# A change to a kernel

A Trainium2 kernel in raw Bass. Each change is traced through the code before it is run; then its result is given, and at the end why.

## The inputs

From the reference program:

~~~python
D_MODEL = 1024
BATCH = 1
SEQ = 512
DEPTH = 1
MLA_HEADS = 8
MLA_NOPE = 64
MLA_ROPE = 32
MLA_V = 64
MLA_Q_LORA = 512
MLA_KV_LORA = 256
DIL_HEADS = 8
DIL_HEAD_DIM = 64
DIL_PATTERNS = ((128, 1), (512, 4), (2048, 16))
DIL_WIDTH = DIL_HEADS * DIL_HEAD_DIM
MIX_WIDTH = MLA_HEADS * MLA_V + DIL_WIDTH
IN_COLS = MLA_Q_LORA + MLA_KV_LORA + MLA_ROPE + 3 * DIL_WIDTH
SPLITS = (MLA_Q_LORA,
          MLA_Q_LORA + MLA_KV_LORA,
          MLA_Q_LORA + MLA_KV_LORA + MLA_ROPE,
          MLA_Q_LORA + MLA_KV_LORA + MLA_ROPE + DIL_WIDTH,
          MLA_Q_LORA + MLA_KV_LORA + MLA_ROPE + 2 * DIL_WIDTH)
D_FF = 2816
CONV_WIDTH = 3
ROPE_THETA = 10000.0
EPS = 1e-6
Q_BLOCK = 128
NEG_INF = -1e30
N_META = 16
SSM_WIDTH = 1024
SSM_GROUP = 16
SSM_GROUPS = SSM_WIDTH // SSM_GROUP
SSM_STATE = 64
DT_MIN = 1e-3
DT_MAX = 1e-1
HGRN_WIDTH = 1024
HGRN_HEAD_DIM = 128
HGRN_HEADS = HGRN_WIDTH // HGRN_HEAD_DIM
HGRN_CHUNK = 16
_drawn_inputs = setup_inputs
def setup_inputs(seed=0):
    out = dict(first_inputs(seed))
    for name, value in second_inputs(seed + 1).items():
        if name != "x":
            out[name + "_2"] = value
    return out
def setup_inputs(seed=0):
    import zlib
    import numpy as np
    out = dict(_drawn_inputs(seed))
    spreads = {}
    factors = {'g_mix_norm': 8.0,
     'g_q_lat': 8.0,
     'g_kv_lat': 8.0,
     'g_mla_q_nope': 8.0,
     'g_mla_q_pe': 8.0,
     'g_mla_k_nope': 8.0,
     'g_mla_k_pe': 8.0,
     'g_dil_q': 8.0,
     'g_dil_k': 8.0,
     'g_ffn_norm': 2.914,
     'b_conv': 7.138,
     'mix_norm_g_2': 3.794,
     'ssm_lambda_re_2': 64.0,
     'ssm_lambda_im_2': 26.2,
     'ssm_log_dt_2': 27.784,
     'ssm_b_re_2': 36.216,
     'ssm_b_im_2': 36.768,
     'ssm_c_re_2': 37.024,
     'ssm_c_im_2': 36.824,
     'hgrn_norm_g_2': 26.353,
     'ffn_norm_g_2': 12.32,
     'conv_b_2': 25.539,
     'final_norm_g_2': 8.117}
    for name, (base, spread) in spreads.items():
        noise = np.random.default_rng([zlib.crc32(name.encode()), seed]).standard_normal(out[name].shape)
        drawn = base * np.exp(spread * noise) if base else spread * noise
        out[name] = __import__('jax').numpy.asarray(drawn.astype(out[name].dtype))
    for name, factor in factors.items():
        out[name] = (out[name] * factor).astype(out[name].dtype)
    return out
~~~

## The kernel

This version passes the check below. Parts that the changes do not touch are left out, as marked.

~~~python
from contextlib import ExitStack
import numpy as np
import concourse.bass as bass
from concourse import mybir
ALU = mybir.AluOpType
ACT = mybir.ActivationFunctionType
F32 = mybir.dt.float32
F32R = mybir.dt.float32r
I32 = mybir.dt.int32
P = 128
D = 1024
KD = D // P
META = 16
SEQ = 512
T1, T2 = SEQ, META + SEQ
HT2 = T2 // 2
QB = SEQ // P
# ... lines 18 to 27 left out
HD = 64
RD = 32
# ... lines 30 to 36 left out
NADA = 15
RING = 2
# ... lines 39 to 48 left out
ROW, NROWS = {}, 0
for _n, _, _k in PARAMS:
    ROW[_n], NROWS = NROWS, NROWS + _k
for _n, _, _ in HEAD_PARAMS:
    ROW[_n], NROWS = NROWS, NROWS + 1
# ... lines 54 to 56 left out
    ident = np.eye(P)
    ones = np.ones((P, P))
    b64 = (p[:, None] // 64 == p[None] // 64) * 1.0
# ... lines 60 to 105 left out
    def gemm(self, name, n, dmas=1):
        self.unit0[name], self.job0[name] = len(self.free), len(self.full)
        for i in range(n):
            self.mark += 1
            self.loads.append(("w", len(self.free), dmas[i] if isinstance(dmas, list) else dmas))
            self.free.append(self.mark)
            self.full.append(self.mark)
    def shared(self, name, units, jobs, dmas=1):
        self.unit0[name], self.job0[name] = len(self.free), len(self.full)
        self.full += [self.mark + 1 + j for j in range(jobs)]
        self.mark += jobs
        for i in range(units):
            self.loads.append(("w", len(self.free), dmas[i] if isinstance(dmas, list) else dmas))
            self.free.append(self.mark)
    def ahead(self, job):
        if job == 0:
            return []
        lo, hi = self.full[job - 2] if job > 1 else 0, self.full[job - 1]
        return [u + NHL for u, f in enumerate(self.free) if lo < f <= hi and u + NHL < len(self.free)]
# ... lines 125 to 128 left out
        for n, (kind, i, d) in enumerate(self.loads):
# ... lines 130 to 132 left out
def make_plan():
    p = Plan()
# ... lines 135 to 144 stand in the diff
    p.shared("dv", 4, QB)
    p.gemm("wo", 8)
# ... lines 147 to 168 left out
def emit(nc, A, out):
# ... lines 170 to 172 left out
    with ctx:
        def sem(name):
            return ctx.enter_context(nc.semaphore(name))
        base = -(-nc.sbuf_base // 64) * 64
        end = nc.sbuf_usable_end
        def at(name, shape, off, dt=F32):
            n = 4 * int(np.prod(shape[1:]))
            assert base + off + n <= end, (name, base + off + n - end)
            return nc.alloc_sbuf_tensor_at(name, shape, dt, offset=base + off)
        cst = at("cst", [P, NCONST], 0)
        o = 4 * NCONST
        par = at("par", [P, 512], o)
        mod = at("mod", [P, 48], o + 2048)
        gsc = at("gsc", [P, 4, 8], o + 2240)
        csil = at("csil", [P, 8], o + 2368)
        small = at("small", [P, 64], o + 2400)
# ... lines 189 to 195 left out
        xT = at("xT", [P, KD, T2], o)
        o += 4 * KD * T2
        NZU = 3
        ZUO = o
        zu = at("zu", [P, NZU, T2], o)
        o += 4 * NZU * T2
        SQO = o
# ... lines 203 to 207 left out
        ZREG = o
# ... lines 209 to 213 left out
        FREE = o
        HT = at("HT", [P, 19, T1], FREE)
        xrow = at("xrow", [P, QB, D], FREE)
        adab = [at(f"adab{i}", [P, 4, 256], FREE + 16384 + 4096 * i) for i in range(NADA)]
        Vm = at("Vm", [P, QB, 512], FREE + 38912)
# ... lines 219 to 225 stand in the diff
        diag = at("diag", [P, QB, P], ZREG + 20480)
        LAT = FREE + 38912 + 16384
        lhi = at("lhi", [P, 6, T1], LAT, F32R)
# ... lines 229 to 242 stand in the diff
        cv = at("cv", [P, 2, 2, T2], FREE + 67584 + 4256)
# ... lines 244 to 251 left out
        TT = [at("TT0", [P, 2 * BP, P], MC + 9216), at("TT1", [P, 2 * BP, P], SQO)]
# ... lines 253 to 305 left out
        ps = ctx.enter_context(nc.psum_tensor("ps", [P, 8, 512], F32))
        def const(name, rows=P, n=P):
            return cst[0:rows, CONST[name]:CONST[name] + n]
# ... lines 309 to 314 left out
        def acc(n, T):
            s = 2 * (n % 2)
            return ps[:, s, 0:T] if T <= 512 else ps[:, s:s + 2, 0:HT2]
# ... lines 318 to 322 left out
        s_xin, s_cst, s_par, s_meta = sem("s_xin"), sem("s_cst"), sem("s_par"), sem("s_meta")
        bulk_in = [sem(f"bulk_in{i}") for i in range(8)]
        s_cst2, s_pos, s_c, acol_done = sem("s_cst2"), sem("s_pos"), sem("s_c"), sem("acol_done")
        xsq_done, diag_done, rs_mm = sem("xsq_done"), sem("diag_done"), sem("rs_mm")
# ... lines 327 to 331 left out
        ada_done, mod_mm, conv_mid = sem("ada_done"), sem("mod_mm"), sem("conv_mid")
        s_silu = sem("s_silu")
        prow_t, par_done = sem("prow_t"), sem("par_done")
        xt_mm, xt_done, meta_t, meta_done = sem("xt_mm"), sem("xt_done"), sem("meta_t"), sem("meta_done")
        sq_done, stat_mm, rs_done = sem("sq_done"), sem("stat_mm"), sem("rs_done")
        zu_done, zhi_done, zlo_done = sem("zu_done"), sem("zhi_done"), sem("zlo_done")
        a_link, v_link, p_link = sem("a_link"), sem("v_link"), sem("p_link")
        tab_ready, tab_done = sem("tab_ready"), sem("tab_done")
# ... lines 340 to 345 stand in the diff
        mixhi, mixlo = sem("mixhi"), sem("mixlo")
        mod_read = sem("mod_read")
# ... lines 348 to 404 left out
        def wait_residual(eng, name, n):
# ... lines 406 to 412 stand in the diff
            dict(src=lat_src, K=4, T=T1, gain=lambda k: col("g_ql", k), shift=None,
                 hi=lambda k: lhi[:, k, :], lo=lambda k: llo[:, k, :]),
            dict(src=lambda k: lat_src(4 + k), K=2, T=T1, gain=lambda k: col("g_kvl", k), shift=None,
# ... lines 416 to 424 left out
        nbase = [0]
        for s in NORMS:
            nbase.append(nbase[-1] + s["K"])
# ... lines 428 to 441 stand in the diff
        TILES = [0]
        for s in GROUPS:
            TILES.append(TILES[-1] + len(s["tiles"]))
        J, U = plan.job0, plan.unit0
        SCAN_STEPS = NC5 - 2
        TS2 = [0, P, 2 * P, 3 * P, T2 - P]
# ... lines 448 to 454 left out
        FFNS = [dict(T=T1, up="w_up", down="w_down", cw="cw", cb="cb", key="b1", g2=40),
                dict(T=T2, up="w_up_2", down="w_down_2", cw="cw2", cb="cb2", key="b2", g2=None)]
        ROTS = [(g, p) for g, s in enumerate(GROUPS) if s["rot"] for p in range(2)]
        def piece(g, p):
            t = GROUPS[g]["tiles"][2 * p:2 * p + 2]
# ... lines 460 to 462 left out
        block = ctx.enter_context(nc.Block())
# ... lines 464 to 542 left out
        def _(sp):
# ... lines 544 to 546 left out
            def ada_block(u):
                r, kind, half = u // 4, u // 2 % 2, u % 2
                c0 = D * (1 - kind) + 256 * r
                if u >= 8:
                    sp.wait_ge(bulk_in[u % 8], 16)
# ... lines 552 to 569 stand in the diff
            stream(sp, n, 8, lambda i, j: w_o[:, :, bass.ds(i * 4 * P + j * P, P)])
# ... lines 571 to 645 left out
        def _(act):
            link = Chain(act, a_link)
            def split_hi(u, i=None, step=4):
                slot, value = plan.landed[plan.w_load[u]]
                act.wait_ge(landed[slot], plus(value, i, 16 * step // NST))
                if u >= NHL:
                    act.wait_ge(marks, plus(plan.free[u - NHL], i, step))
                act.activation(whi[u % NHL][:], stage[slot][:], ACT.Copy).then_inc(hi_done, 1)
# ... lines 654 to 672 left out
            for name, src, k in PARAMS:
# ... lines 674 to 676 left out
                while done < k:
                    b, p0 = divmod(r0 + done, P)
                    m = min(k - done, P - p0)
                    act.dma_start(prow[p0:p0 + m, b, :], v[done:done + m, :]).then_inc(s_par, 16)
                    done += m
            act.wait_ge(prow_t, 1)
            act.activation(csil[:, :], ps[:, 2, 0:KD], ACT.Silu).then_inc(s_silu, 1)
            act.wait_ge(pads, 1)
            act.wait_ge(s_xin, 16 * QB)
            for t in range(QB):
# ... lines 687 to 699 stand in the diff
            def z_high(n, k):
                s, b = NORMS[n], nbase[n]
# ... lines 702 to 716 stand in the diff
                        act.wait_ge(ghead_done, g - 1)
                act.activation(sqg[g % 2][:, i, :], src, ACT.Square).then_inc(sq_done if g < 0 else gsq_done, 1)
                if g < 0:
                    act.activation(HT[:, t, :], src, ACT.Copy).then_inc(emptied[job % 2], 1)
                else:
                    gain = GROUPS[g]["gain"][i]
                    act.activation(HT[:, t, :], src, ACT.Identity, scale=col(gain), bias=0.0).then_inc(emptied[job % 2], 1)
            def lat_scale(n):
                s = NORMS[n]
                act.wait_ge(stat_mm, sbase[n + 1])
# ... lines 727 to 737 stand in the diff
            raw("kvl", 0)
            raw("kvl", 1)
# ... lines 740 to 746 left out
            for k in range(2):
                z_high(2, k)
# ... lines 749 to 769 stand in the diff
                n = J[name] + j
                ahead(name, j)
# ... lines 772 to 790 stand in the diff
# ... lines 791 to 795 left out
                    act.activation(PT[:, q % 2, 0, 0:w], ps[:, 4, 0:w], ACT.Copy).then_inc(at_pt[0], 1)
# ... lines 797 to 1038 left out
        def _(pe):
# ... lines 1040 to 1052 left out
            def gemm(name, j, x_hi, x_lo, T, ks=KD, i=None, fresh=None):
                n, u = J[name] + j, U[name] + j
                pe.wait_ge(split_done, plus(u + 1, i, 4))
                wait_emptied(pe, n, i)
                products(n, T, ks, lambda a, k: a[u % NHL][:, k * P:(k + 1) * P], x_hi, x_lo, fresh)\
                    .then_inc(marks, 1)
            def zx(part):
                return lambda k, a, b: part[:, k, a:b]
            pe.wait_ge(s_cst, 16)
            pe.wait_ge(s_c, 16)
            pe.transpose(ps[:, 2, 0:KD], crows[:, :], const("ident", KD, KD)).then_inc(prow_t, 1)
            pe.wait_ge(s_xin, 16 * QB)
            for k in range(KD):
                if k >= 2:
                    pe.wait_ge(xt_done, k - 1)
# ... lines 1068 to 1082 stand in the diff
                mm = pe.transpose(ps[:, 7, k * META:(k + 1) * META], metar[:, k * P:(k + 1) * P],
                                  const("ident", META, META))
            mm.then_inc(meta_t, 1)
            def norm_stats(n):
                s = NORMS[n]
                for k in range(s["K"]):
                    pe.wait_ge(sq_done, sbase[n] + k + 1)
                    for b, t0, t1 in halves(s["T"]):
                        mm = pe.matmul(ps[:, 4 + b, 0:t1 - t0], const("ones"), sq[:, (nbase[n] + k) % 2, t0:t1],
# ... lines 1092 to 1138 stand in the diff
                    out = ps[:, 2 * (n % 2), 0:512]
                    for k in range(ks):
                        uu, o = (U[name] + k // kw) % NHL, (k % kw) * 512
                        if j == 0 and k % kw == 0:
                            pe.wait_ge(split_done, U[name] + k // kw + 1)
                        for a, x in ((whi, xh), (wlo, xh), (whi, xl)):
# ... lines 1145 to 1150 stand in the diff
                if g == 0:
                    pe.wait_ge(s_cst2, 16)
                    pe.wait_ge(rs_done, 3)
                else:
                    pe.wait_ge(grs_done, g)
                for m in range(len(s["tiles"])):
                    mm = pe.matmul(ps[:, 4 + m, :], const(s["ones"]), sqg[g % 2][:, m, :], start=True, stop=True)
# ... lines 1158 to 1171 stand in the diff
                    mm = pe.matmul(ps[:, 1 + 2 * m, :], const("r%d" % GROUPS[g]["w"]), HT[:, t0 + m, :], start=True, stop=True)
                mm.then_inc(grot_mm, 1)
            lat = (zx(lhi), zx(llo))
            kvl = tuple((lambda k, a, b, q=q: q[:, 4 + k, a:b]) for q in (lhi, llo))
            def several(name, j, ks, x):
                n, u = J[name] + j, U[name]
                pe.wait_ge(split_done, u + 1)
                wait_emptied(pe, n)
                products(n, T1, ks, lambda a, k: a[u % NHL][:, (ks * j + k) * P:(ks * j + k + 1) * P], *x)\
# ... lines 1181 to 1186 stand in the diff
            z1("dq", 0)
# ... lines 1188 to 1223 stand in the diff
                    pe.wait_ge(at_mask, 2 * (q - 1))
# ... lines 1225 to 1261 left out
                mm.then_inc(at_o, 1)
# ... lines 1263 to 1268 stand in the diff
                if t >= 4:
                    values(t - 4)
                if 3 <= t < NS + 3:
                    turn(t - 3)
# ... lines 1273 to 1282 stand in the diff
                for kind, c, n in FFN_ORDER:
# ... lines 1284 to 1510 left out
        def _(dve):
            link = Chain(dve, v_link)
            def split_lo(u, i=None, step=4):
                dve.wait_ge(hi_done, plus(u + 1, i, step))
                dve.tensor_tensor(wlo[u % NHL][:], stage[plan.w_load[u] % NST][:], whi[u % NHL][:].bitcast(F32),
                                  ALU.subtract).then_inc(split_done, 1)
# ... lines 1517 to 1529 left out
                    dve.scalar_tensor_tensor(out=zu[:, (b + k) % NZU, 0:T], in0=s["src"](k), scalar=s["gain"](k),
                                             in1=rs[:, 0:T], op0=ALU.mult, op1=ALU.mult).then_inc(zu_done, 1)
# ... lines 1532 to 1539 left out
            def table(w):
# ... lines 1541 to 1546 left out
                link(dve.tensor_scalar(tab[:, 2 * w + 1, :], r, PI, -PI, ALU.min, ALU.max))
# ... lines 1548 to 1584 stand in the diff
                    k = 2 * r + i
# ... lines 1586 to 1591 stand in the diff
                    dve.wait_ge(zlo_done, b + k - NZU + 1)
                dve.scalar_tensor_tensor(out=zu[:, (b + k) % NZU, 0:s["T"]], in0=s["src"](k), scalar=s["gain"](k),
                                         in1=rs[:, 0:s["T"]], op0=ALU.mult, op1=ALU.mult).then_inc(zu_done, 1)
            def z_low(n, k):
                s, b = NORMS[n], nbase[n]
                dve.wait_ge(zhi_done, b + k + 1)
# ... lines 1598 to 1628 stand in the diff
            def ada(a):
                g, k = divmod(a, KD)
# ... lines 1631 to 1641 stand in the diff
                dve.tensor_tensor(mod[:, KD * g:KD * g + KD], ps[:, 3, 0:KD],
                                  par[:, ROW["b_ada"] + KD * g:ROW["b_ada"] + KD * g + KD], ALU.add).then_inc(mod_read, 1)
            def ahead(name, j):
                for u in plan.ahead(J[name] + j):
                    split_lo(u)
            def rotated(g, p):
                t0, n, w = piece(g, p)
# ... lines 1649 to 1651 left out
                for m in range(n):
                    ins = dve.tensor_tensor(rtp[:, m, :], ps[:, 1 + 2 * m, :], tab[:, w + 1, :], ALU.mult)
                ins.then_inc(gsin_done, 1)
                dve.wait_ge(gsin_done, i + 1)
                dve.wait_ge(gcos_done, i + 1)
                link(dve.tensor_tensor(HT[:, t0:t0 + n, :], HT[:, t0:t0 + n, :], rtp[:, 0:n, :], ALU.add))
            def scaled(g):
                s = GROUPS[g]
                n, t0 = len(s["tiles"]), s["tiles"][0]
# ... lines 1661 to 1734 stand in the diff
                scale = (HD + RD if kind == "mla" else HD) ** -0.5
# ... lines 1736 to 1738 left out
                dve.tensor_tensor_reduce(pb[:, q % 4, r, 0:w], ps[:, 2 * (q % 2) + r, 0:w],
# ... lines 1740 to 1745 stand in the diff
                if 1 <= t <= NS:
# ... lines 1747 to 1980 left out
                link(dve.tensor_tensor(dtmp[:, :, :], const("ident", SH, SH).unsqueeze(1).to_broadcast(shape),
                                       Dg[:, 8 * b:8 * b + 8].unsqueeze(2).to_broadcast(shape), ALU.mult))
# ... lines 1983 to 2154 left out
                dve.scalar_tensor_tensor(out=x, in0=x, scalar=NORMS[6]["gain"](k), in1=rs[:, 0:T1],
                                         op0=ALU.mult, op1=ALU.mult).then_inc(fin_done, 1)
        @block.gpsimd
        def _(pool):
            pool.dma_start(posi[:, :], A["positions"][0:1, :].to_broadcast([P, SEQ])).then_inc(s_pos, 16)
            pool.memset(small[:, 0:8], EPS).then_inc(pads, 1)
            for name, src, rep in HEAD_PARAMS:
                b, p0 = divmod(ROW[name], P)
                w = P // rep
                for r in range(rep):
                    pool.dma_start(prow[p0:p0 + 1, b, r * w:(r + 1) * w], A[src][0:1, :]).then_inc(s_par2, 16)
# ... lines 2166 to 2172 stand in the diff
                    pool.wait_ge(ada_done, a - 15 - RING)
                g, k = divmod(a, KD)
                pool.dma_start(ring[0 if g == 2 else 1][a % RING][:, :], w_ada[:, k, g * D:(g + 1) * D])\
                    .then_inc(ring_in[a % RING], 16)
            def cosines(g, p):
                t0, n, w = piece(g, p)
                pool.wait_ge(grot_mm, ROTS.index((g, p)) + 1)
# ... lines 2180 to 2195 stand in the diff
# ... lines 2196 to 2338 left out
~~~

## The check

Each version is built for the chip and then run in the instruction-level simulator with its race detector on. The run must end, and the outputs must be finite and agree with the reference within bounds. A version can fail by a data race, a semaphore race, a deadlock, NaN or inf, wrong values, a read of memory that it has not written, or a refusal by the build. The simulator fills memory that was never written with NaN and refuses most reads of bytes that still belong to an earlier tile. The race detector takes semaphore waits and drains, with what follows from them, as order. Queue order serves between TensorE's matmuls and transposes, except in the row-tile case below; on another engine it does not order a compute instruction's write after an earlier compute instruction's read, whatever the distance. It also counts as data races, when nothing orders them, two engines on one PSUM bank and 32-partition quadrant, reads included; two matmuls from different row tiles of one tiling mode into one bank and quadrant; and two Pool instructions in which different Q7 cores both read or both write the same 16 partitions, the cores being counted from each operand's start partition. A wait on an engine's compute instruction covers its earlier compute instructions. Most reads of SBUF or PSUM bytes last written under another tensor's name are refused, padding included.

## Change 1, to the kernel above

~~~diff
--- before.py
+++ after.py
@@ -135,10 +135,10 @@
     p.gemm("ql", 4)
     p.gemm("kvl", 2)
     p.gemm("dq", 4)
+    p.gemm("dk", 4)
+    p.shared("qp", 1, 2, 8)
     p.gemm("kpe", 1, 4)
-    p.shared("qp", 1, 2, 8)
     p.shared("kn", 1, 4, 8)
-    p.gemm("dk", 4)
     p.shared("qn01", 1, 2, 8)
     p.shared("qn23", 1, 2, 8)
     p.shared("mv", 1, QB, 2)
@@ -219,7 +219,6 @@
         Vd = at("Vd", [P, QB, 512], FREE + 38912 + 8192)
         sqg = [at("sqg0", [P, NLN, T1], FREE + 38912 + 8192), at("sqg1", [P, NLN, T1], FREE + 38912)]
         prow = at("prow", [P, NBLK, P], ZREG)
-        posi = at("posi", [P, T1], ZREG + 2048, I32)
         metar = at("metar", [META, D], ZREG + 8192)
         crows = at("crows", [KD, P], ZREG + 6144)
         xsq = at("xsq", [P, D], ZREG + 16384)
@@ -229,14 +228,15 @@
         llo = at("llo", [P, 6, T1], LAT + 12288, F32R)
         pb = at("pb", [P, 4, 2, T1], LAT)
         PT = at("PT", [P, 2, 2, T1], LAT + 16384)
-        posf = at("posf", [P, T1], ZREG + 4096)
-        angt = at("angt", [P, 2, T1], ZREG + 12288)
         TAB = LAT + 24576
         tab = at("tab", [P, 4, T1], TAB)
-        acol = [at(f"acol{i}", [P, 256], TAB + 8192 + 1024 * i) for i in range(8)]
-        asum = at("asum", [P, D], TAB + 8192)
+        acol = [at(f"acol{i}", [P, 256], TAB + 8192 + 1024 * i) for i in range(4)]
+        posi = at("posi", [P, T1], TAB + 12288, I32)
+        posf = at("posf", [P, T1], TAB + 14336)
+        angt = at("angt", [P, 2, T1], TAB + 8192)
+        asum = {g: at(f"asum{g}", [P, D], b) for g, b in ((2, TAB + 8192), (3, SQO), (4, TAB + 8192), (5, TAB + 12288))}
         rtp = at("rtp", [P, 2, T1], TAB + 8192 + 4096)
-        ring = [[at(f"ring{n}{i}", [P, D], b + 4096 * i) for i in range(RING)] for n, b in enumerate((FREE + 28672, ZUO))]
+        ring = [[at(f"ring{n}{i}", [P, D], b + 4096 * i) for i in range(RING)] for n, b in enumerate((FREE + 16384, ZUO))]
         ghi = [at(f"ghi{i}", [P, 8, T2], FREE + 16896 * i, F32R) for i in range(2)]
         glo = [at(f"glo{i}", [P, 8, T2], FREE + 33792 + 16896 * i, F32R) for i in range(2)]
         ub = at("ub", [P, 2, 2 + T2], FREE + 67584)
@@ -340,6 +340,7 @@
         gsq_done, gstat_mm, grs_done = sem("gsq_done"), sem("gstat_mm"), sem("grs_done")
         grot_mm, gcos_done, gsin_done, ghead_done = (sem("grot_mm"), sem("gcos_done"),
                                                               sem("gsin_done"), sem("ghead_done"))
+        gln_done = sem("gln_done")
         at_s, at_mask, at_exp, at_t, at_o = sem("at_s"), sem("at_mask"), sem("at_exp"), sem("at_t"), sem("at_o")
         at_pt = [sem("at_pt0"), sem("at_pt1")]
         at_rec, at_p = sem("at_rec"), sem("at_p")
@@ -406,7 +407,7 @@
             wait_job_out(eng, J[name] + n - 2)
             wait_job_out(eng, J[name] + n - 1)
         def lat_src(k):
-            return HT[:, 8 + k, :]
+            return HT[:, (14, 15, 16, 17, 12, 13)[k], :]
         NORMS = [
             dict(src=lambda k: tok(xT, k, T1), K=8, T=T1, gain=lambda k: gsc[:, 0, k:k + 1],
                  shift=lambda k: mod[:, k:k + 1], hi=lambda k: zhi[:, k, 0:T1], lo=lambda k: zlo[:, k, 0:T1]),
@@ -428,14 +429,14 @@
         sbase = [max(b - KD, 0) for b in nbase]
         GROUPS = [
             dict(tiles=[0, 1, 2, 3], gain=["gdq"] * 4, ones="b64", w=64, rot=True),
+            dict(tiles=[4, 5, 6, 7], gain=["gdk"] * 4, ones="b64", w=64, rot=True),
             dict(tiles=[16, 17, 18], gain=["gqp", "gqp", "gkp"], ones="b32", w=32, rot=True),
             dict(tiles=[12, 13, 14, 15], gain=["gkn"] * 4, ones="b64", w=64, rot=False),
-            dict(tiles=[4, 5, 6, 7], gain=["gdk"] * 4, ones="b64", w=64, rot=True),
             dict(tiles=[8, 9, 10, 11], gain=["gqn"] * 4, ones="b64", w=64, rot=False),
         ]
         RAW = {}
-        for name, n, t0, g, i0 in (("ql", 4, 8, -2, 0), ("kvl", 2, 12, -1, 0), ("dq", 4, 0, 0, 0), ("kpe", 1, 18, 1, 2),
-                                   ("qp", 2, 16, 1, 0), ("kn", 4, 12, 2, 0), ("dk", 4, 4, 3, 0), ("qn01", 2, 8, 4, 0),
+        for name, n, t0, g, i0 in (("ql", 4, 14, -2, 0), ("kvl", 2, 12, -1, 0), ("dq", 4, 0, 0, 0), ("dk", 4, 4, 1, 0),
+                                   ("qp", 2, 16, 2, 0), ("kpe", 1, 18, 2, 2), ("kn", 4, 12, 3, 0), ("qn01", 2, 8, 4, 0),
                                    ("qn23", 2, 10, 4, 2)):
             for j in range(n):
                 RAW[plan.job0[name] + j] = (t0 + j, g, i0 + j)
@@ -552,18 +553,22 @@
                 if u >= NADA:
                     sp.wait_ge(acol_done, 1)
                 sp.dma_start(adab[u % NADA][:, :, :], w_ada[:, 4 * half:4 * half + 4, c0:c0 + 256]).then_inc(bulk_in[u % 8], 16)
+            for u in range(4):
+                ada_block(u)
             load_unit(sp, 0, unit_views("ql", 0))
             load_unit(sp, 1, unit_views("ql", 1))
-            for u in range(8):
+            for u in range(4, 8):
                 ada_block(u)
             load_unit(sp, 2, unit_views("ql", 2))
+            for u in range(8, 12):
+                ada_block(u)
             load_unit(sp, 3, unit_views("ql", 3))
-            for u in range(8, 16):
+            for u in range(12, 16):
                 ada_block(u)
             sp.dma_start(cst[:, 3 * P:], A["consts"][:, 3 * P:]).then_inc(s_cst2, 16)
             n = 4
-            for name, count in (("kvl", 2), ("dq", 4), ("kpe", 1), ("qp", 1), ("kn", 1), ("dk", 4), ("qn01", 1),
-                                ("qn23", 1), ("mv", 1), ("dv", 4)):
+            for name, count in (("kvl", 2), ("dq", 4), ("dk", 4), ("qp", 1), ("kpe", 1), ("kn", 1), ("qn01", 1), ("qn23", 1),
+                                ("mv", 1), ("dv", 4)):
                 for j in range(count):
                     load_unit(sp, n, unit_views(name, j))
                     n += 1
@@ -687,13 +692,11 @@
                 link(act.activation(xsq[:, :], xrow[:, t, :], ACT.Square, accum_out=small[:, 48 + t:49 + t]))
             link(act.activation(small[:, 52:56], small[:, 48:52], ACT.Ln, scale=1.0 / D, bias=small[:, 0:1]))
             act.activation(small[:, 56:60], small[:, 52:56], ACT.Exp, scale=-0.5).then_inc(xsq_done, 1)
-            for k in range(KD):
-                act.wait_ge(xt_mm, k + 1)
-                act.activation(xT[:, k, META:T2], ps[:, 5 + k % 2, :], ACT.Copy).then_inc(xt_done, 1)
+            split_hi(0)
+            split_hi(1)
             act.wait_ge(rs_mm, 1)
             act.activation(rs[:, 0:T1], ps[:, 3, :], ACT.Copy).then_inc(rs_done, 1)
-            for u in range(4):
-                split_hi(u)
+            split_hi(2)
             def ahead(name, j):
                 for u in plan.ahead(J[name] + j):
                     split_hi(u)
@@ -702,15 +705,21 @@
                 act.wait_ge(zu_done, b + k + 1)
                 act.activation(s["hi"](k), zu[:, (b + k) % NZU, 0:s["T"]], ACT.Identity,
                                bias=s["shift"](k) if s["shift"] else 0.0).then_inc(zhi_done, 1)
-            for k in range(KD):
+            z_high(0, 0)
+            z_high(0, 1)
+            split_hi(3)
+            for k in range(2, KD):
                 z_high(0, k)
-            def raw(name, j):
+            def raw(name, j, split=True):
                 job = J[name] + j
                 t, g, i = RAW[job]
-                ahead(name, j)
+                if split:
+                    ahead(name, j)
                 act.wait_ge(marks, plan.full[job])
-                src = ps[:, (0, 2, 1, 3)[j], :] if name == "ql" else acc(job, T1)
-                if i == 0 or name == "kpe":
+                src = ps[:, 1, :] if (name, j) == ("ql", 2) else acc(job, T1)
+                if name[0:2] == "qn" and j == 0:
+                    act.wait_ge(ada_done, KD - 1 if name == "qn01" else KD)
+                if i == 0:
                     if g in (0, 1):
                         act.wait_ge(stat_mm, sbase[g + 2])
                     elif g >= 2:
@@ -727,11 +736,15 @@
                 act.wait_ge(zu_done, nbase[n])
                 link(act.activation(rs[:, 0:T1], ps[:, 3 + n, :], ACT.Ln, scale=1.0 / (s["K"] * P), bias=small[:, 0:1]))
                 act.activation(rs[:, 0:T1], rs[:, 0:T1], ACT.Exp, scale=-0.5).then_inc(rs_done, 1)
-            def group_scale(g):
+            def group_log(g):
                 s = GROUPS[g]
                 n = len(s["tiles"])
                 act.wait_ge(gstat_mm, g + 1)
-                link(act.activation(sqg[g % 2][:, 0:n, :], ps[:, 4:4 + n, :], ACT.Ln, scale=1.0 / s["w"], bias=small[:, 0:1]))
+                act.activation(sqg[g % 2][:, 0:n, :], ps[:, 4:4 + n, :], ACT.Ln, scale=1.0 / s["w"], bias=small[:, 0:1])\
+                    .then_inc(gln_done, 1)
+            def group_exp(g):
+                n = len(GROUPS[g]["tiles"])
+                act.wait_ge(gln_done, g + 1)
                 act.activation(sqg[g % 2][:, 0:n, :], sqg[g % 2][:, 0:n, :], ACT.Exp, scale=-0.5).then_inc(grs_done, 1)
             for j in range(4):
                 raw("ql", j)
@@ -749,21 +762,28 @@
             raw("dq", 3)
             act.wait_ge(tab_ready, 2)
             act.activation(tab[:, :, :], tab[:, :, :], ACT.Sin).then_inc(tab_done, 1)
-            raw("kpe", 0)
-            group_scale(0)
-            for j in range(2):
-                raw("qp", j)
-            for j in range(4):
-                raw("kn", j)
-            group_scale(1)
             raw("dk", 0)
             raw("dk", 1)
+            group_log(0)
             raw("dk", 2)
-            group_scale(2)
+            group_exp(0)
             raw("dk", 3)
+            raw("qp", 0)
+            ahead("kpe", 0)
+            group_log(1)
+            raw("qp", 1)
+            group_exp(1)
+            raw("kpe", 0, False)
+            raw("kn", 0)
+            raw("kn", 1)
+            group_log(2)
+            raw("kn", 2)
+            group_exp(2)
+            raw("kn", 3)
             raw("qn01", 0)
-            group_scale(3)
+            group_log(3)
             raw("qn01", 1)
+            group_exp(3)
             raw("qn23", 0)
             raw("qn23", 1)
             def value_out(name, j, V):
@@ -772,19 +792,22 @@
                 act.wait_ge(ghead_done, 4 if name == "mv" else 5)
                 act.wait_ge(marks, plan.full[n])
                 act.activation(V[:, j, :], acc(n, T1), ACT.Copy).then_inc(emptied[n % 2], 1)
-            for j in range(QB):
-                value_out("mv", j, Vm)
-            group_scale(4)
+            value_out("mv", 0, Vm)
+            value_out("mv", 1, Vm)
+            group_log(4)
+            value_out("mv", 2, Vm)
+            group_exp(4)
+            value_out("mv", 3, Vm)
             for j in range(QB):
                 value_out("dv", j, Vd)
-            for u in range(U["wo"], U["wo"] + 3):
-                split_hi(u)
             def exps(t, r):
                 w = (STEPS[t][2] + 1) * P
                 act.wait_ge(at_mask, 2 * t + r + 1)
                 act.activation(pb[:, t % 4, r, 0:w], pb[:, t % 4, r, 0:w], ACT.Exp, bias=least(t, r), scale=-1.0,
                                accum_out=total(t, r)).then_inc(at_exp, 1)
             for t in range(NS + 5):
+                if 6 <= t < 9:
+                    split_hi(U["wo"] + t - 6)
                 if t < NS:
                     exps(t, 0)
                 if 3 <= t < NS + 3:
@@ -1068,15 +1091,11 @@
                 for t in range(QB):
                     mm = pe.transpose(ps[:, 5 + k % 2, t * P:(t + 1) * P], xrow[:, t, k * P:(k + 1) * P], const("ident"))
                 mm.then_inc(xt_mm, 1)
-            pe.wait_ge(diag_done, 1)
-            for t in range(QB):
-                mm = pe.matmul(ps[:, 3, t * P:(t + 1) * P], const("ones"), diag[:, t, :], start=True, stop=True)
-            mm.then_inc(rs_mm, 1)
             pe.wait_ge(s_par, 16 * n_par)
             pe.wait_ge(s_par2, 16 * n_par2)
             for b in range(NBLK):
                 r = min(P, NROWS - b * P)
-                mm = pe.transpose(ps[:, 4, b * P:b * P + r], prow[0:r, b, :], const("ident", r, r))
+                mm = pe.transpose(ps[:, 1, b * P:b * P + r], prow[0:r, b, :], const("ident", r, r))
             mm.then_inc(prow_t, 1)
             pe.wait_ge(s_meta, 16)
             for k in range(KD):
@@ -1092,47 +1111,56 @@
                                        start=k == 0, stop=k == s["K"] - 1)
                     mm.then_inc(stat_mm, 1)
             def block_sums(r):
-                pe.wait_ge(acol_done, 2 * r + 2)
-                if r == 0:
-                    pe.wait_ge(par_done, 1)
                 if r in (1, 2):
                     pe.wait_ge(xt_done, KD)
                 if r == 3:
                     pe.wait_ge(meta_done, 1)
+                pe.wait_ge(acol_done, 2 * r + 2)
                 for kind in range(2):
+                    u = 4 * r + 2 * kind + 1
+                    pe.wait_ge(bulk_in[u % 8], 16 * (u // 8 + 1))
                     for i in range(2):
-                        mm = pe.matmul(ps[:, 4 + r, 2 * i + kind:2 * i + kind + 1], acol[2 * r + kind][:, i * P:(i + 1) * P],
-                                       const("ones", n=1), start=True, stop=True)
+                        o = ps[:, 4 + r, 2 * i + kind:2 * i + kind + 1]
+                        for k in range(4):
+                            pe.matmul(o, adab[u % NADA][:, k, i * P:(i + 1) * P], csil[:, 4 + k:5 + k], start=k == 0, stop=False)
+                        mm = pe.matmul(o, acol[2 * (r % 2) + kind][:, i * P:(i + 1) * P], const("ones", n=1),
+                                       start=False, stop=True)
                 mm.then_inc(mod_mm, 1)
             def first_products(k):
                 pe.wait_ge(zlo_done, k + 1)
-                for j in range(4):
+                for j in range(3):
                     if k == 0:
                         pe.wait_ge(split_done, j + 1)
                     for a, x in ((whi, zhi), (whi, zlo), (wlo, zhi)):
-                        mm = pe.matmul(ps[:, (0, 2, 1, 3)[j], :], a[j][:, k * P:(k + 1) * P], x[:, k, 0:T1],
+                        mm = pe.matmul(ps[:, (0, 2, 1)[j], :], a[j][:, k * P:(k + 1) * P], x[:, k, 0:T1],
                                        start=(k == 0 and a is whi and x is zhi), stop=(k == KD - 1 and a is wlo))
                     if k == KD - 1:
                         mm.then_inc(marks, 1)
             block_sums(0)
+            pe.wait_ge(diag_done, 1)
+            for t in range(QB):
+                mm = pe.matmul(ps[:, 3, t * P:(t + 1) * P], const("ones"), diag[:, t, :], start=True, stop=True)
+            mm.then_inc(rs_mm, 1)
             block_sums(1)
             for k in range(KD):
                 first_products(k)
-                if k in (0, 3):
-                    block_sums(2 + k // 3)
+                if k in (1, 3):
+                    block_sums(2 + k // 2)
             def ada_sums(g):
                 pe.wait_ge(ada_done, KD * (g - 1))
                 if g > 2:
                     pe.wait_ge(mod_read, g - 2)
+                else:
+                    pe.wait_ge(gsin_done, len(ROTS))
                 for k in range(KD):
-                    mm = pe.matmul(ps[:, 3, k:k + 1], asum[:, k * P:(k + 1) * P], const("ones", n=1), start=True, stop=True)
+                    mm = pe.matmul(ps[:, 3, k:k + 1], asum[g][:, k * P:(k + 1) * P], const("ones", n=1), start=True, stop=True)
                 mm.then_inc(mod_mm, 1)
             def lat_stats(n):
                 for k in range(NORMS[n]["K"]):
                     pe.wait_ge(sq_done, sbase[n] + k + 1)
                     pe.matmul(ps[:, 3 + n, :], const("ones"), sqg[n - 1][:, k, :], start=k == 0,
                               stop=k == NORMS[n]["K"] - 1).then_inc(stat_mm, 1)
-            def tokens_out(name, units, jobs, xh, xl, ks, kw, starts=TS2):
+            def tokens_out(name, units, jobs, xh, xl, ks, kw, starts=TS2, at={}):
                 for j in range(jobs):
                     n = J[name] + j
                     wait_emptied(pe, n)
@@ -1145,6 +1173,8 @@
                             mm = pe.matmul(out, x(k, starts[j], starts[j] + P), a[uu][:, o:o + 512],
                                            start=(k == 0 and a is whi and x is xh), stop=(k == ks - 1 and x is xl))
                     mm.then_inc(marks, 1)
+                    if j in at:
+                        group_stats(at[j])
             def group_stats(g):
                 s = GROUPS[g]
                 pe.wait_ge(gsq_done, TILES[g + 1])
@@ -1158,14 +1188,11 @@
                 mm.then_inc(gstat_mm, 1)
             def group_rot(g, p):
                 t0, n, _ = piece(g, p)
-                last = {0: J["dq"] + 3, 1: J["qp"] + 1, 3: J["dk"] + 3}[g]
+                last = [J["dq"] + 3, J["dk"] + 3, J["qp"] + 1][g] if (g, p) != (2, 1) else J["kpe"]
                 wait_job_out(pe, last)
                 wait_job_out(pe, last - 1)
                 if g == 0 and p == 0:
                     pe.wait_ge(s_cst2, 16)
-                    pe.wait_ge(mod_read, 1)
-                elif (g, p) == (3, 0):
-                    pe.wait_ge(mod_read, 2)
                 if (g, p) != (0, 0):
                     pe.wait_ge(gsin_done, ROTS.index((g, p)))
                 for m in range(n):
@@ -1181,6 +1208,7 @@
                     .then_inc(marks, 1)
             def z1(name, j):
                 gemm(name, j, zx(zhi), zx(zlo), T1)
+            z1("ql", 3)
             z1("kvl", 0)
             lat_stats(1)
             z1("kvl", 1)
@@ -1188,36 +1216,36 @@
             lat_stats(2)
             for j in range(1, 4):
                 z1("dq", j)
-            ada_sums(2)
-            z1("kpe", 0)
+            z1("dk", 0)
             group_rot(0, 0)
+            z1("dk", 1)
             group_stats(0)
+            group_rot(0, 1)
+            z1("dk", 2)
+            z1("dk", 3)
             pe.wait_ge(zlo_done, nbase[3])
             several("qp", 0, 4, lat)
-            group_rot(0, 1)
+            group_rot(1, 0)
+            group_stats(1)
             several("qp", 1, 4, lat)
-            for j in range(4):
-                several("kn", j, 2, kvl)
-                if j == 1:
-                    group_rot(1, 0)
-            group_stats(1)
             group_rot(1, 1)
-            z1("dk", 0)
-            z1("dk", 1)
-            z1("dk", 2)
+            z1("kpe", 0)
+            several("kn", 0, 2, kvl)
+            group_rot(2, 0)
+            several("kn", 1, 2, kvl)
             group_stats(2)
-            z1("dk", 3)
-            ada_sums(3)
+            several("kn", 2, 2, kvl)
+            group_rot(2, 1)
+            several("kn", 3, 2, kvl)
             several("qn01", 0, 4, lat)
-            group_rot(3, 0)
             group_stats(3)
             several("qn01", 1, 4, lat)
-            group_rot(3, 1)
             several("qn23", 0, 4, lat)
             several("qn23", 1, 4, lat)
-            tokens_out("mv", 1, QB, *kvl, 2, 2)
-            group_stats(4)
+            ada_sums(2)
+            tokens_out("mv", 1, QB, *kvl, 2, 2, at={1: 4})
             tokens_out("dv", 4, QB, zx(zhi), zx(zlo), KD, 2)
+            ada_sums(3)
             def scores(q):
                 kind, hp, i = STEPS[q]
                 if q >= 2:
@@ -1263,6 +1291,7 @@
             pe.wait_ge(ghead_done, 5)
             wait_job_out(pe, J["dv"] + 2)
             wait_job_out(pe, J["dv"] + 3)
+            pe.wait_ge(mod_read, 2)
             for t in range(NS + 4):
                 if t < NS:
                     scores(t)
@@ -1273,10 +1302,10 @@
             pe.wait_ge(mixlo, 8)
             for j in range(8):
                 gemm("wo", j, zx(mhi), zx(mlo), T1)
-                if j == 4:
+                if j == 6:
                     ada_sums(4)
+            norm_stats(3)
             ada_sums(5)
-            norm_stats(3)
             def ffn(b):
                 f = FFNS[b]
                 T = f["T"]
@@ -1548,37 +1577,24 @@
                 link(dve.tensor_scalar(t, r, np.pi / 2, -2 * np.pi, ALU.is_gt, ALU.mult))
                 link(dve.scalar_tensor_tensor(out=a, in0=r, scalar=np.pi / 2, in1=t, op0=ALU.add, op1=ALU.add))
                 dve.tensor_scalar(a, a, PI, -PI, ALU.min, ALU.max).then_inc(tab_ready, 1)
-            dve.wait_ge(s_cst, 16)
-            dve.wait_ge(s_pos, 16)
-            link(dve.tensor_copy(posf[:, :], posi[:, :]))
-            for w in range(2):
-                table(w)
-            dve.wait_ge(xsq_done, 1)
-            for t in range(QB):
-                ins = dve.tensor_scalar(diag[:, t, :], const("ident"), small[:, 56 + t:57 + t], None, ALU.mult)
-            ins.then_inc(diag_done, 1)
-            dve.wait_ge(prow_t, 2)
-            dve.tensor_copy(par[:, 0:NROWS], ps[:, 4, 0:NROWS]).then_inc(par_done, 1)
-            dve.wait_ge(par_done, 1)
-            link(dve.tensor_scalar(mod[:, 8:16], par[:, ROW["b_ada"] + 8:ROW["b_ada"] + 16], 1.0, None, ALU.add))
-            dve.wait_ge(meta_t, 1)
-            dve.tensor_copy(xT[:, :, 0:META], ps[:, 7, 0:KD * META].rearrange("p (k t) -> p k t", k=KD))\
-               .then_inc(meta_done, 1)
+            def column(r, kind, k):
+                o = acol[2 * (r % 2) + kind][:, :]
+                u = 4 * r + 2 * kind
+                if k == 0:
+                    dve.wait_ge(bulk_in[u % 8], 16 * (u // 8 + 1))
+                    if r >= 2:
+                        dve.wait_ge(mod_mm, r - 1)
+                w, c = adab[u % NADA][:, k, :], csil[:, k:k + 1]
+                if k == 0:
+                    link(dve.tensor_scalar(o, w, c, None, ALU.mult))
+                elif k < 3:
+                    link(dve.scalar_tensor_tensor(out=o, in0=w, scalar=c, in1=o, op0=ALU.mult, op1=ALU.add))
+                else:
+                    dve.scalar_tensor_tensor(out=o, in0=w, scalar=c, in1=o, op0=ALU.mult, op1=ALU.add).then_inc(acol_done, 1)
             def block(r):
                 for kind in range(2):
-                    o = acol[2 * r + kind][:, :]
-                    for half in range(2):
-                        u = 4 * r + 2 * kind + half
-                        dve.wait_ge(bulk_in[u % 8], 16 * (u // 8 + 1))
-                        for kk in range(4):
-                            w, c = adab[u % NADA][:, kk, :], csil[:, 4 * half + kk:4 * half + kk + 1]
-                            if half + kk == 0:
-                                link(dve.tensor_scalar(o, w, c, None, ALU.mult))
-                            elif 4 * half + kk < KD - 1:
-                                link(dve.scalar_tensor_tensor(out=o, in0=w, scalar=c, in1=o, op0=ALU.mult, op1=ALU.add))
-                            else:
-                                dve.scalar_tensor_tensor(out=o, in0=w, scalar=c, in1=o, op0=ALU.mult, op1=ALU.add)\
-                                    .then_inc(acol_done, 1)
+                    for k in range(4):
+                        column(r, kind, k)
             def modulation(r):
                 dve.wait_ge(mod_mm, r + 1)
                 for i in range(2):
@@ -1586,6 +1602,23 @@
                     link(dve.scalar_tensor_tensor(out=gsc[:, 0, k:k + 1], in0=ps[:, 4 + r, 2 * i:2 * i + 1],
                                                   scalar=mod[:, 8 + k:9 + k], in1=col("g_mix", k), op0=ALU.add, op1=ALU.mult))
                     link(dve.tensor_tensor(mod[:, k:k + 1], ps[:, 4 + r, 2 * i + 1:2 * i + 2], col("b_ada", k), ALU.add))
+            dve.wait_ge(s_silu, 1)
+            for k in range(KD):
+                dve.wait_ge(xt_mm, k + 1)
+                dve.tensor_copy(xT[:, k, META:T2], ps[:, 5 + k % 2, :]).then_inc(xt_done, 1)
+                column(0, k // 4, k % 4)
+            dve.wait_ge(s_cst, 16)
+            dve.wait_ge(xsq_done, 1)
+            for t in range(QB):
+                ins = dve.tensor_scalar(diag[:, t, :], const("ident"), small[:, 56 + t:57 + t], None, ALU.mult)
+            ins.then_inc(diag_done, 1)
+            dve.wait_ge(prow_t, 2)
+            dve.tensor_copy(par[:, 0:NROWS], ps[:, 1, 0:NROWS]).then_inc(par_done, 1)
+            dve.wait_ge(par_done, 1)
+            link(dve.tensor_scalar(mod[:, 8:16], par[:, ROW["b_ada"] + 8:ROW["b_ada"] + 16], 1.0, None, ALU.add))
+            dve.wait_ge(meta_t, 1)
+            dve.tensor_copy(xT[:, :, 0:META], ps[:, 7, 0:KD * META].rearrange("p (k t) -> p k t", k=KD))\
+               .then_inc(meta_done, 1)
             def z_unit(n, k):
                 s, b = NORMS[n], nbase[n]
                 if b + k >= NZU:
@@ -1598,31 +1631,31 @@
                 dve.scalar_tensor_tensor(out=s["lo"](k), in0=zu[:, (b + k) % NZU, 0:s["T"]],
                                          scalar=s["shift"](k) if s["shift"] else 0.0, in1=s["hi"](k).bitcast(F32),
                                          op0=ALU.add, op1=ALU.subtract).then_inc(zlo_done, 1)
-            dve.wait_ge(s_silu, 1)
-            block(0)
+            split_lo(0)
+            split_lo(1)
             block(1)
-            for u in range(4):
-                split_lo(u)
             dve.wait_ge(rs_done, 1)
             modulation(0)
+            split_lo(2)
             z_unit(0, 0)
             z_unit(0, 1)
             z_low(0, 0)
+            z_low(0, 1)
             block(2)
             modulation(1)
             z_unit(0, 2)
-            z_low(0, 1)
             z_unit(0, 3)
             z_low(0, 2)
+            z_low(0, 3)
             block(3)
             modulation(2)
             z_unit(0, 4)
-            z_low(0, 3)
             z_unit(0, 5)
             z_low(0, 4)
+            z_low(0, 5)
+            split_lo(3)
             modulation(3)
             z_unit(0, 6)
-            z_low(0, 5)
             z_unit(0, 7)
             z_low(0, 6)
             z_low(0, 7)
@@ -1631,11 +1664,11 @@
                 w = ring[0 if g == 2 else 1][a % RING]
                 dve.wait_ge(ring_in[a % RING], 16 * ((a - 16) // RING + 1))
                 if k == 0:
-                    dve.wait_ge(mod_mm, g + 2)
-                    dve.tensor_scalar(asum[:, :], w[:, :], csil[:, k:k + 1], None, ALU.mult).then_inc(ada_done, 1)
+                    dve.wait_ge(mod_mm, 4 if g < 4 else 5)
+                    dve.tensor_scalar(asum[g][:, :], w[:, :], csil[:, k:k + 1], None, ALU.mult).then_inc(ada_done, 1)
                 else:
                     dve.wait_ge(ada_done, a - 16)
-                    dve.scalar_tensor_tensor(out=asum[:, :], in0=w[:, :], scalar=csil[:, k:k + 1], in1=asum[:, :],
+                    dve.scalar_tensor_tensor(out=asum[g][:, :], in0=w[:, :], scalar=csil[:, k:k + 1], in1=asum[g][:, :],
                                              op0=ALU.mult, op1=ALU.add).then_inc(ada_done, 1)
             def read_mod(g):
                 dve.wait_ge(mod_mm, g + 3)
@@ -1661,74 +1694,74 @@
                 dve.wait_ge(grs_done, g + 1)
                 dve.tensor_tensor(HT[:, t0:t0 + n, :], HT[:, t0:t0 + n, :], sqg[g % 2][:, 0:n, :], ALU.mult)\
                    .then_inc(ghead_done, 1)
-            for j in range(1, 4):
-                ahead("ql", j)
+            ahead("ql", 1)
+            dve.wait_ge(s_pos, 16)
+            link(dve.tensor_copy(posf[:, :], posi[:, :]))
+            table(0)
+            ahead("ql", 2)
+            ahead("ql", 3)
+            table(1)
             ahead("kvl", 0)
             ada(16)
             ahead("kvl", 1)
-            ada(17)
+            dve.wait_ge(rs_done, 2)
             ahead("dq", 0)
-            dve.wait_ge(rs_done, 2)
             for k in range(4):
                 z_unit(1, k)
                 if k:
                     z_low(1, k - 1)
             z_low(1, 3)
             ahead("dq", 1)
-            ada(18)
-            ada(19)
+            ada(17)
             ahead("dq", 2)
             dve.wait_ge(rs_done, 3)
             z_unit(2, 0)
             z_unit(2, 1)
             z_low(2, 0)
             z_low(2, 1)
+            ada(18)
+            ahead("dq", 3)
+            ada(19)
             ada(20)
+            ahead("dk", 0)
+            rotated(0, 0)
+            ahead("dk", 1)
+            rotated(0, 1)
+            ahead("dk", 2)
+            scaled(0)
+            ahead("dk", 3)
             ada(21)
-            ahead("dq", 3)
-            ada(22)
-            ada(23)
+            ahead("qp", 0)
+            rotated(1, 0)
             ahead("kpe", 0)
-            read_mod(2)
-            ahead("qp", 0)
-            rotated(0, 0)
             ahead("qp", 1)
-            rotated(0, 1)
-            scaled(0)
-            for j in range(4):
-                ahead("kn", j)
-            rotated(1, 0)
-            ahead("dk", 0)
             rotated(1, 1)
             scaled(1)
-            ahead("dk", 1)
-            ada(24)
-            ada(25)
-            ahead("dk", 2)
-            ada(26)
-            ada(27)
-            ahead("dk", 3)
-            ada(28)
-            ada(29)
+            ada(22)
+            ahead("kn", 0)
+            rotated(2, 0)
+            ahead("kn", 1)
+            ahead("kn", 2)
+            rotated(2, 1)
             scaled(2)
+            ahead("kn", 3)
             ahead("qn01", 0)
-            ada(30)
-            ada(31)
+            ada(23)
             ahead("qn01", 1)
-            read_mod(3)
-            rotated(3, 0)
+            scaled(3)
             ahead("qn23", 0)
-            rotated(3, 1)
-            scaled(3)
             ahead("qn23", 1)
+            read_mod(2)
             for j in range(QB):
                 ahead("mv", j)
             ahead("dv", 0)
+            ada(24)
             scaled(4)
             for j in range(1, QB):
                 ahead("dv", j)
-            for u in range(U["wo"], U["wo"] + 3):
-                split_lo(u)
+            for a in range(25, 32):
+                ada(a)
+            read_mod(3)
             def masked(q, r):
                 kind, hp, i = STEPS[q]
                 w = (i + 1) * P
@@ -1740,6 +1773,8 @@
                                          cst[:, CONST[kind] + 512 - w:CONST[kind] + 512], -scale, 3e38, ALU.add,
                                          ALU.min, least(q, r)).then_inc(at_mask, 1)
             for t in range(NS + 5):
+                if 6 <= t < 9:
+                    split_lo(U["wo"] + t - 6)
                 if t < NS:
                     masked(t, 0)
                     masked(t, 1)
@@ -2166,7 +2201,7 @@
             pool.dma_start(metar[:, :], A["meta_tokens_2"]).then_inc(s_meta, 16)
             def ada_load(a):
                 if a in (16, 17):
-                    pool.wait_ge(zlo_done, nbase[1])
+                    pool.wait_ge(mod_mm, 4)
                 elif a in (24, 25):
                     pool.wait_ge(zlo_done, nbase[3])
                 if a >= 16 + RING:
@@ -2180,16 +2215,15 @@
                 pool.wait_ge(tab_done, 1)
                 pool.tensor_tensor(HT[:, t0:t0 + n, :], HT[:, t0:t0 + n, :],
                                    tab[:, w:w + 1, :].to_broadcast([P, n, T1]), ALU.mult).then_inc(gcos_done, 1)
-            for a in range(16, 26):
+            for a in range(16, 23):
                 ada_load(a)
-            for g, p in ROTS[0:4]:
+            cosines(*ROTS[0])
+            cosines(*ROTS[1])
+            ada_load(23)
+            for g, p in ROTS[2:]:
                 cosines(g, p)
-            for a in range(26, 32):
+            for a in range(24, 34):
                 ada_load(a)
-            for g, p in ROTS[4:]:
-                cosines(g, p)
-            ada_load(32)
-            ada_load(33)
             for t in range(NS):
                 w = (STEPS[t][2] + 1) * P
                 pool.wait_ge(at_rec, t + 1)
~~~

### Trace

1. Hunks in order.
- Plan: dk moves ahead of qp, and qp ahead of kpe.
- Memory: `acol` drops to 4 buffers; `posi`, `posf`, `angt` move into TAB; `asum` becomes four buffers (`asum2`, `asum4` at TAB+8192, `asum3` at SQO, `asum5` at TAB+12288); ring 0 moves to FREE+16384, ring 1 stays at ZUO.
- New semaphore `gln_done`.
- `lat_src` uses HT tiles 14 to 17, 12, 13; GROUPS and RAW are renumbered.
- SP: new load order.
- ACT: xT copies removed, splits earlier, `qn` waits on `ada_done`, `group_scale` split in two.
- PE: `par` transposes go to bank 1; odd adab units are multiplied directly; three ql jobs in `first_products`; rotations, statistics and `ada_sums` move.
- DVE: xT copies and `column`; tables later; `ada` writes `asum[g]`.
- Pool: ring waits and load order change.

2. SP and the adab slots. Slot u%15 at FREE+16384+4096i ends at FREE+77824, below TAB = FREE+79872. Unit 15 reuses slot 0. It waits `acol_done, 1`, and unit 0 is an even unit read only by `column(0, 0, k)`, whose k=3 instruction makes that increment. SP waits `bulk_in[u % 8]` at 16 before units 8 to 15, so their increments stay apart. Closed.

3. `block_sums`. For r=0 PE reads units 1 and 3 after `bulk_in` reaches 16, `csil[4:8]`, and `acol[0]`, `acol[1]` after `acol_done` 2. Who orders csil for PE? DVE waited `s_silu, 1` before its columns, and PE waits on DVE's count. Buffer reuse: `column(2, ...)` waits `mod_mm, 1`, `column(3, ...)` waits 2. Column groups in bank 4+r finish one before the next starts, so a later start clearing the bank's bits (the Trainium skill, PSUM) harms no open sum. Banks 5 and 6 wait `xt_done` 8, bank 7 waits `meta_done`. Closed.

4. Early progress. DVE copies xT k after `xt_mm` k+1; PE's k>=2 waits `xt_done` k-1: trips 0, 4 and 7 advance. PE's `block_sums(0)` needs `acol_done` 2, produced in that DVE loop. Then `diag_done`, `rs_mm`, `rs_done` follow; ACT needs only splits 0 and 1 before it. `first_products(1)` needs `zlo_done` 2, and `z_low(0, 1)` precedes `block(2)`. `first_products(3)` needs 4, and `z_low(0, 3)` precedes `block(3)`. No cycle. Bank 1 holds the parameter rows until DVE copies them, and PE's first product there waits on a later DVE `zlo_done`.

5. ql job 2 uses bank 1, job 3 uses `acc(3)` = bank 2, which held job 1; `gemm` has `wait_emptied`. `group_rot` uses banks 1 and 3 long after `raw("ql", 2)`, with waits on later ACT outputs. `ada_sums(2)` writes bank 3 after `gsin_done` 6, so the DVE reads of rotations are done. Closed.

6. TAB region. `angt` covers TAB+8192 to TAB+12288, exactly the four acols. DVE passed `modulation(3)`, which waits `mod_mm` 4, before `table(0)`, so PE's acol reads are over. `posi` is loaded at TAB+12288, untouched before. `rtp` covers posi and posf only after both tables, whose operations are linked. `asum2` starts in `ada(16)`, after `table(1)`. Closed.

7. HT tiles and ring 0. Ring 0 slots are tiles 8, 9 and 10, 11. Loads 16 and 17 wait `mod_mm` 4, after every adab read. `raw("qn01", 0)` waits `ada_done` 7, that is a=22, the last use of slot 0; qn23 waits 8, that is a=23 in slot 1. Load 23 waits `ada_done` 6 (a=21, after `scaled(0)`), and cosines 0 and 1 do not depend on it. Latents in tiles 12 to 17 are overwritten by qp and kn, whose products follow `zlo_done, nbase[3]`. Closed.

8. Groups. Group 1 writes sqg1 after `stat_mm, sbase[3]`. `group_stats(1)` waits `grs_done, 1`; ACT issues `group_exp(0)` before `raw("dk", 3)`, which feeds it. kpe is now item 2 of group 2, no longer its first writer. `gln_done` orders Ln before Exp. Closed.

9. `asum3` at SQO. What lies there? The code gives `ZUO = o`, then `o += 4 * NZU * T2`, then `SQO = o`. With NZU=3 and T2=528 that is 6336 bytes, so SQO = ZUO+6336. Ring 1 is `b + 4096 * i` with b = ZUO, each `[P, D]` = 4096 bytes: slot 0 is ZUO to ZUO+4096, slot 1 is ZUO+4096 to ZUO+8192. `asum3` is ZUO+6336 to ZUO+10432. Slot 1 and `asum3` share ZUO+6336 to ZUO+8192, 1856 bytes per partition, or 464 floats. `at` asserts only the end of SBUF, so the overlap builds.

10. Is the shared range kept apart in time? For g=3, a=24 to 31; `ring[0 if g == 2 else 1][a % RING]` puts a=25 in slot 1. Pool's `ada_load(25)` waits `zlo_done` 14 and `ada_done` 25-15-2 = 8, that is `ada(23)`. It does not wait for `ada(24)`. DVE's `ada(24)` waits `ring_in[0]` at 16*((24-16)//2+1) = 80 and `mod_mm` 4, then writes all of `asum[3]`. It does not wait `ring_in[1]` at 80. So the DMA write of ring slot 1 and the DVE write of asum3 touch the same 1856 bytes and nothing orders them. DVE's earlier `ring_in[1]` wait, in `ada(23)`, was for 64, the load before.

11. Can another wait close it? Slot 0's completion for a=24 says nothing of a=25: the Trainium skill, in its DMA page, says DMAs are ordered only by their completion semaphores. The DVE waits between `ada(23)` and `ada(24)` concern splits, scales and `read_mod(2)`, none fed by ring load 25. The conflict is present on every schedule.

12. Further consequences. `ada(25)` reads slot 1 while writing `asum3`, and the tail of slot 1 may carry bytes last written as asum3. Middle trip: load 27 waits `ada_done` 10 (a=25) and lands over partial sums held in columns 0 to 463 of `asum3`. The values would be wrong too, but the unordered pair at a=24/25 is met first.

13. Remaining: `asum4` over `asum2` waits `mod_mm` 5, and `asum5` over `rtp` comes after all rotations. The `wo` splits spread over the attention steps depend on partly omitted lines, with no fault shown.

14. Ranking: the certain fault is the overlap of `ring11` with `asum3`, first met as two unordered writes, DMA load 25 against DVE `ada(24)`. A refused read under another name or wrong sums would come at `ada(25)` or later. The forecast is a data race.

Verdict before the run: it fails with a data race (chance of passing: 4 in 100).

### Result

The version failed with a data race.

~~~text
RaceCondition: Single-core race (core 0)
WRITE(asum3_112) without proper synchronization with prior op WRITE(ring11_119) that updates ring_in1 to 80, but this WRITE only waited on ring_in1 >= 64. The prior op is SDMA packets on SWDGE queue 0 (qPoolDynamic) engines 0,1,2,3,4,5,6,7,8,9,10,11,12,13,14,15 (#27 on engine 0).
Prior Instruction I-17296 :  PL DMACopy wait:S[ada_done]>=8 out=[dt.float32@ring11_119_set:[[1024, 128], [1, 1024]]] in=[dt.float32@in_w_ada_dram_set+789504:[[6144, 128], [1, 1024]]] queue=qPoolDynamic mode=Copy oob_is_err=True cce_op=AluOpType.bypass single_packet=False ant_dge_precooked=False  update:S[ring_in1]+=16
Current Instruction I-13455 : DVE TensorScalarPtr wait:S[mod_mm]>=4 out=[dt.float32@asum3_112_set:[[1024, 128], [1, 1024]]] in=[dt.float32@ring10_118_set:[[1024, 128], [1, 1024]], dt.float32@csil_53_set:[[8, 128], [1, 1]]] op0=AluOpType.mult reverse0=False op1=AluOpType.bypass reverse1=False apply_transpose=False is_tensor_scalar_addr=False is_scalar_tensor_tensor=False is_tensor_tensor_scan=False negate_second_output=False  update:S[ada_done]++1
~~~

## Trying a fix

Steps 9 and 10 found this: the prior write is load 25 into `ring11` (`ring_in1` to 80), and the current one is `ada(24)` into `asum3`, having waited only for 64. `asum3` needs other bytes; those of `asum2` are free once `read_mod(2)` has passed.

~~~diff
--- before.py
+++ after.py
@@ -235,5 +235,5 @@
         posf = at("posf", [P, T1], TAB + 14336)
         angt = at("angt", [P, 2, T1], TAB + 8192)
-        asum = {g: at(f"asum{g}", [P, D], b) for g, b in ((2, TAB + 8192), (3, SQO), (4, TAB + 8192), (5, TAB + 12288))}
+        asum = {g: at(f"asum{g}", [P, D], b) for g, b in ((2, TAB + 8192), (3, TAB + 8192), (4, TAB + 8192), (5, TAB + 12288))}
         rtp = at("rtp", [P, 2, T1], TAB + 8192 + 4096)
         ring = [[at(f"ring{n}{i}", [P, D], b + 4096 * i) for i in range(RING)] for n, b in enumerate((FREE + 16384, ZUO))]
~~~

`ada(24)` follows `read_mod(2)`, whose `mod_mm` 5 covers PE's reads of `asum2`; `ada(32)` likely follows `read_mod(3)`, whose 6 covers `asum3`. No ring slot reaches TAB+8192, and `rtp` starts at its end. No space or count changes. The risk is a hidden second fault: `ada_sums(4)`, `norm_stats(3)` and the attention splits moved against left-out lines. A pass is somewhat more likely. Chance of passing: 66 in 100.

The patched version passed the check.

The patched version passed, so the simulator found no fault in the new placement or in the moved lines; it was not run on a chip. The patch cures the fault: `asum3` and the ring slots now share no bytes. It gives up a buffer apart from `asum2`, but `read_mod(2)` already preceded `ada(24)`. That `ada(32)` follows `read_mod(3)` was a guess at left-out lines, marked likely.

## Why change 1 failed

The deciding rule comes from the check: two writes to shared bytes need an order, in one direction or the other. Here neither exists: `ada(24)` does not wait for load 25, and load 25 does not wait for `ada(24)`. Before the change the single `asum` stood at TAB+8192, away from both slots at ZUO, so running the sum ahead of the next load touched no common bytes.

A chip would be harmed. The code makes the bytes shared, and the Trainium skill's DMA page says data is known to have landed only at the full completion count. Either the load overwrites part of the sum, or the sum overwrites weights that `ada(25)` reads (not run).

The trace in hindsight. The trace's forecast was right, and steps 9 and 10 decided it. The message prints no addresses, so the shared 1856 bytes rest on the code. The result bears out step 11: no other wait covers load 25. The second fault in step 12, load 27 over columns 0 to 463 of `asum3`, recounts correctly but was not run; the patched version lacks it, since the ranges are disjoint. Step 6 rested partly on the left-out body of `table`, and step 13 on partly omitted attention lines. The placements of `angt`, `posi`, `asum4` and `asum5` stand unchanged in the patched version. There `asum4` also follows `asum3` on the same bytes, so the `mod_mm` 5 of step 13 no longer suffices alone; `read_mod(3)` supplies 6.

To carry over. When a change gives a buffer a new base among overlaid SBUF regions, compute its byte range against each buffer in use at that time, including ones that run past the region they are named for, such as two 4096-byte ring slots in a 6336-byte area. For any overlap in which one side writes, find the wait or explicit drain that puts one access after the other, in either direction. To come after a DMA, a wait on its full completion count, or on something that itself waited for that count, gives that order.
